# A change to a kernel

A Trainium2 kernel in Tile. Each change is traced through the code before it is run; then its result is given, and at the end why.

## The inputs

From the reference program:

~~~python
D_MODEL = 1024
BATCH = 1
SEQ = 256
DEPTH = 2
N_MIXERS = 2
S5_GROUP = 16
S5_GROUPS = D_MODEL // S5_GROUP
S5_STATE = 64
HEAD_DIM = 64
N_HEADS = D_MODEL // HEAD_DIM
D_ATTN = N_HEADS * HEAD_DIM
DILATED_PAIRS = ((128, 1), (512, 4), (2048, 16))
N_DIL_GROUPS = len(DILATED_PAIRS)
ATTN_BLOCK = 128
N_BUCKETS = 32
MAX_DISTANCE = 2048
D_FF = ((8 * D_MODEL // 3 + 127) // 128) * 128
N_EXPERTS = 8
TOP_K = 2
D_FF_EXPERT = 7 * D_MODEL // 2
N_S5_LAYERS = (DEPTH + 1) // 2
N_ATTN_LAYERS = DEPTH // 2
DEEPNORM_ALPHA = (2 * DEPTH) ** 0.25
DEEPNORM_BETA = (8 * DEPTH) ** -0.25
LN_EPS = 1e-5
NEG_INF = -1e30
kernel_name = 'hybrid_s5_dilated_attn_moe_deepnorm'
~~~

The reference program's inputs, by name, type and shape:

~~~text
x: float32 [1, 256, 1024]
s5_w_in: float32 [1, 1024, 1024]
s5_a_re: float32 [1, 64, 64]
s5_a_im: float32 [1, 64, 64]
s5_log_dt: float32 [1, 64]
s5_b_re: float32 [1, 64, 64, 16]
s5_b_im: float32 [1, 64, 64, 16]
s5_c_re: float32 [1, 64, 16, 64]
s5_c_im: float32 [1, 64, 16, 64]
s5_d: float32 [1, 1024]
s5_w_glu: float32 [1, 1024, 2048]
attn_w_qkv: float32 [1, 1024, 9216]
attn_w_o: float32 [1, 1024, 1024]
rel_bias: float32 [32, 16]
ffn_w1: float32 [1, 1024, 2816]
ffn_w3: float32 [1, 1024, 2816]
ffn_w2: float32 [1, 2816, 1024]
moe_w_router: float32 [1, 1024, 8]
moe_w1: float32 [1, 8, 1024, 3584]
moe_w3: float32 [1, 8, 1024, 3584]
moe_w2: float32 [1, 8, 3584, 1024]
ln_g: float32 [2, 2, 1024]
ln_b: float32 [2, 2, 1024]
~~~

## The kernel

This version passes the check below. Parts that the changes do not touch are left out, as marked.

~~~python
import math
from contextlib import ExitStack
import numpy as np
import concourse.bass as bass
import concourse.tile as tile
from concourse import mybir
from concourse._compat import with_exitstack
F32 = mybir.dt.float32
F32R = mybir.dt.float32r
I32 = mybir.dt.int32
U32 = mybir.dt.uint32
ACTF = mybir.ActivationFunctionType
ALU = mybir.AluOpType
AX = mybir.AxisListType
PSUM = bass.MemoryType.PSUM
DRAM = bass.MemoryType.DRAM
D, S, G, P, C, H = 1024, 256, 64, 64, 16, 16
FF, FE, E = 2816, 3584, 8
NFP = FF // 256
NJ = FE // 512
ALPHA = 4.0 ** 0.25
EPS = 1e-5
NEG = -1e30
MAGIC = 12582912.0
NVEC = 9
# ... lines 26 to 33 stand in the diff
    def __init__(self, nc, seq, raw, pairs):
        self.nc, self.seq = nc, seq
        self.free, self.pairs = list(raw), list(pairs)
        self.loaded, self.ready = {}, {}
        self.nload = self.nsplit = self.cur = 0
        self.last, self.gone = [], []
        self.load()
    def cuts(self, i, tail):
        if i == 0:
            return [lambda q, c=c: q[:, 1024 * c:1024 * c + 1024] for c in range(2)]
        if i < len(self.seq) - tail:
            return [lambda q: q]
        return [lambda q, c=c: q.rearrange("p (f c) -> p f c", c=1024)[:, :, 512 * c:512 * c + 512] for c in range(2)]
    def load(self):
        while self.free and self.nload < len(self.seq):
# ... lines 49 to 53 left out
            t = self.free.pop(0)
# ... lines 55 to 58 left out
    def add(self, raw=(), pairs=()):
        self.free.extend(raw)
        self.pairs.extend(pairs)
        self.load()
    def split(self, upto, eng=None):
        while self.nsplit in self.loaded and self.nsplit <= upto:
            i = self.nsplit
            _, n, s = self.seq[i]
            if s:
                if not self.pairs:
                    return
                t = self.loaded.pop(i)
                pair = self.pairs.pop(0)
                hi, lo = pair
                for cut in self.cuts(i, 6):
                    t_, h_, l_ = (cut(q[:, 0:n]) for q in (t, hi, lo))
                    self.nc.scalar.copy(out=h_, in_=t_)
                    (eng or self.nc.vector).tensor_tensor(out=l_, in0=t_, in1=h_, op=ALU.subtract)
                self.ready[i] = pair
                self.back(t)
            else:
                self.ready[i] = self.loaded.pop(i)
            self.nsplit += 1
            self.load()
    def retire(self, buf):
        self.gone.append(buf)
        self.free, self.pairs = ([p for p in q if p is not buf] for q in (self.free, self.pairs))
    def back(self, buf):
        if not any(buf is g for g in self.gone):
            (self.pairs if isinstance(buf, tuple) else self.free).append(buf)
    def release(self):
        for p in self.last:
            self.back(p)
        self.last = []
        self.load()
    def take(self):
        self.split(self.cur)
        self.cur += 1
        return self.ready.pop(self.cur - 1)
    def get(self, ahead=9, hold=False, eng=None):
        if not hold:
            self.release()
        self.split(self.cur + ahead, eng)
        p = self.ready.pop(self.cur)
        self.last.append(p)
        self.cur += 1
        return p
@with_exitstack
def trunk(ctx: ExitStack, tc: tile.TileContext, a, out, dbg=None):
    nc = tc.nc
    ctx.enter_context(tc.manual_schedule())
    V, A, T, Q = nc.vector, nc.scalar, nc.tensor, nc.gpsimd
# ... lines 111 to 113 left out
    def pool(name, bufs=1, **k):
        return tc.tile_pool(name=name, bufs=bufs, reuse_waits="tile", **k)
# ... lines 116 to 118 left out
    dram = ctx.enter_context(tc.tile_pool(name="dram", bufs=1, space=DRAM))
    raw = [ring.tile([128, 2048], F32, name=f"raw{i}") for i in range(4)]
    pairs = []
    seq = []
    for i in range(4):
        seq.append((a["w_in"][i], 2048, False))
    for i in range(8):
        seq.append((a["w_glu"][i], 2048, True))
    for i in range(3 * NFP):
        seq.append((a["ffn"][i], 2048, True))
# ... lines 129 to 132 left out
    for i in range(4):
        seq.append((a["w_o"][i], 2048, True))
# ... lines 135 to 141 left out
    moe_seq = []
    for n in range(E * NJ + 1):
        for m, qs in ((n, range(4)), (n - 1, (4, 5))):
            if 0 <= m < E * NJ:
                moe_seq += [(piece(m // NJ, 6 * (m % NJ) + q), 2048, False) for q in qs]
    idn = const.tile([128, 160], F32, name="idn")
    ident, ident4 = idn[:, 0:128], idn[:, 128:160]
    uni = const.tile([128, 256], F32, name="uni")
    lnT = const.tile([128, 4, 2, 8], F32, name="lnT")
    ones, iota = uni[:, 0:128], uni[:, 128:256]
    xT = [act.tile([128, 8, S], F32R, name=f"xT{i}") for i in range(2)]
    s5 = ExitStack()
    sp = s5.enter_context(pool("s5", side="right"))
    pm = s5.enter_context(pool("s5m", side="right"))
    prep = ExitStack()
# ... lines 157 to 162 left out
    A.dma_start(out=x0T[:, 0:4, :], in_=a["xT"][:, 0:4, :])
    A.dma_start(out=x0T[:, 4:8, :], in_=a["xT"][:, 4:8, :])
    A.dma_start(out=bb, in_=a["s5b"])
    A.dma_start(out=idn, in_=a["ident"])
    A.dma_start(out=cc, in_=a["s5c"])
    ws = Stream(nc, seq + moe_seq, raw, pairs)
    A.dma_start(out=uni, in_=a["uni"][:, 0:256])
    A.dma_start(out=lnT, in_=a["lnT"])
# ... lines 171 to 183 left out
        V.scalar_tensor_tensor(out=o, in0=in0, scalar=s, in1=in1, op0=op0, op1=op1)
        return o
    def tt(in0, in1, op, o=None):
        o = tmp() if o is None else o
        V.tensor_tensor(out=o, in0=in0, in1=in1, op=op)
        return o
    M_, A_, S_ = ALU.mult, ALU.add, ALU.subtract
    done = {}
    def expo(z, key):
# ... lines 193 to 196 left out
        n = ts(t, MAGIC + 127.0, S_)
# ... lines 198 to 208 left out
        V.tensor_scalar(out=e, in0=t.bitcast(I32), scalar1=23, scalar2=None, op0=ALU.logical_shift_left)
        yield
        done[key] = stt(p, 1.0, e.bitcast(F32), A_, M_, o=p)
    def sincos(th, key):
        t = ts(th, 2.0 / math.pi, M_, MAGIC, A_)
        yield
        n = ts(t, MAGIC, S_)
# ... lines 216 to 222 left out
        r2 = tt(r, r, M_)
# ... lines 224 to 226 left out
        s = tt(s, r2, M_, o=s)
# ... lines 228 to 230 left out
        s = tt(s, r2, M_, o=s)
        yield
        s = tt(s, r, M_, o=s)
        yield
        s = tt(s, r, A_, o=s)
# ... lines 236 to 238 left out
        c = tt(c, r2, M_, o=c)
# ... lines 240 to 242 left out
        c = tt(c, r2, M_, o=c)
# ... lines 244 to 250 left out
        k = ts(k, MAGIC, S_, o=k)
# ... lines 252 to 281 left out
        V.reciprocal(out=den, in_=den)
# ... lines 283 to 316 left out
        tt(c, c, M_, o=c2)
        stt(s_, 2.0, c, M_, M_, o=sc)
        q = tt(s_, s_, M_, o=sqt)
        yield
        tt(c2, q, S_, o=c2)
# ... lines 322 to 341 left out
    def big(ap):
# ... lines 343 to 360 left out
    tt(mag, mag, M_, o=r2t)
# ... lines 362 to 366 left out
    py = ps.enter_context(pool("ps_y", bufs=2, space=PSUM))
# ... lines 368 to 383 left out
        A.copy(out=uT[:, m:m + 2], in_=pu)
# ... lines 385 to 392 left out
    def place(u, dst, sign=1.0):
        for h in range(2):
            pp = slice(64 * h, 64 * h + 64)
            A.mul(out=dst[pp, ..., C * h:C * h + C], in_=sets[u][0][pp], mul=sign)
    for h in range(2):
        pp = slice(64 * h, 64 * h + 64)
        cs_ = slice(C * h, C * h + C)
        A.copy(out=cpad[pp, 0, :, cs_], in_=cc[pp, 0])
        A.mul(out=cpad[pp, 1, :, cs_], in_=cc[pp, 1], mul=-1.0)
# ... lines 402 to 415 left out
        tt(e, r2t, M_, o=o)
# ... lines 417 to 450 left out
        A.copy(out=rtab[m % 2][:, :, 1:64], in_=r2t[:, 4 * m:4 * m + 4, None].to_broadcast([128, 4, 63]))
# ... lines 452 to 496 left out
    def s5_out(m, p):
# ... lines 498 to 500 left out
        for i in range(4):
            for eo in (1, 0):
                for jj in range(4):
                    r = p[:, i, jj].rearrange("p c t -> p (c t)")
                    q = slice(32 * jj, 32 * jj + 32)
                    T.matmul(y[q, 1, :] if eo else y[q, 0, 1:128], lhsT=cpad[:, 2 - 2 * eo + i // 2, 4 * m + jj, :],
                             rhs=r if eo else r[:, 0:127], start=False, stop=True, tile_position=(0, 32 * jj),
                             skip_group_check=True)
# ... lines 509 to 512 left out
        A.copy(out=gT[0][:, m, :], in_=gt)
# ... lines 514 to 529 left out
        A.mul(out=dd[:, m, :], in_=ident, mul=prm[:, 96 + m:97 + m])
# ... lines 531 to 537 left out
    pairs.extend(tuple(ringp.tile([128, 2048], F32R, name=f"sp{i}_{h}") for h in range(2)) for i in range(2))
    ws.add(pairs=pairs)
# ... lines 540 to 547 left out
        T.matmul(pb_, lhsT=o[:, 384:384 + H], rhs=o[:, 0:384], start=True, stop=True)
        A.copy(out=vs, in_=pb_)
        A.dma_start(out=vecs[:, 3 * i:3 * i + 3, :], in_=vs.rearrange("p (a b) -> p a b", b=128))
# ... lines 551 to 553 left out
    def glu(n, vg, hf, pp, tag):
# ... lines 555 to 558 left out
        for t in range(2):
            for k in range(4):
                kk = 4 * hf + k
                x_ = [g_[:, kk, t * 128:t * 128 + 128] for g_ in gT]
# ... lines 563 to 589 left out
    x1 = [xx[:, D * i:D * i + D] for i in range(2)]
# ... lines 591 to 599 left out
    pairs.append(tuple(ring2.tile([128, 2048], F32R, name=f"sp2_{h}") for h in range(2)))
# ... lines 601 to 603 left out
    ws.add(pairs=pairs[2:] + [pair4])
    lst = work.tile([128, 2, 2, 6], F32, name="lst", bufs=1)
# ... lines 606 to 612 left out
    def residual_steps(t, n, src):
        xs = x1[t][:, n * 512:n * 512 + 512]
        return [lambda: V.scalar_tensor_tensor(out=xs, in0=xs, scalar=ALPHA, in1=src, op0=M_, op1=A_),
                lambda: V.bn_stats(out=lst[:, t, n, :], in_=xs)]
    def ln_power(t):
        mv, q = lmv[:, t, :], lr_[:, t]
        V.bn_aggr(out=mv, in_=lst[:, t])
        V.tensor_scalar(out=q[:, 0:1], in0=mv[:, 1:2], scalar1=EPS, scalar2=None, op0=A_)
        Q.tensor_tensor(out=q[:, 1:2], in0=q[:, 0:1], in1=mhalf, op=ALU.pow)
# ... lines 622 to 624 left out
        V.scalar_tensor_tensor(out=w_, in0=y, scalar=v, in1=y, op0=M_, op1=M_)
        V.tensor_scalar(out=w_, in0=w_, scalar1=-0.5, scalar2=1.5, op0=M_, op1=A_)
        V.tensor_tensor(out=y, in0=y, in1=w_, op=M_)
    def ln_scale(t):
        ln_root(t)
        for n in range(2):
            xs = x1[t][:, n * 512:n * 512 + 512]
# ... lines 632 to 640 left out
    def turned(i, t, tr, lnw=None, plain=None):
        cs = slice(t * 128, t * 128 + 128)
        f_ = lnw.tile([128, 8, 128], F32, tag="lnf", name="lnf") if plain is None else plain[:, :, cs]
        for j in range(5):
            if j < 4:
                g_, b_ = ([lnT[:, i, q, k:k + 1] for k in (j, 4 + j)] for q in range(2))
# ... lines 647 to 668 left out
        A.activation(out=sg, in_=glu_o[n, 1][t], func=ACTF.Sigmoid)
# ... lines 670 to 679 left out
    A.copy(out=sv[0], in_=glu_o[1, 0][0])
    V.tensor_copy(out=sv[1], in_=glu_o[1, 0][1])
# ... lines 682 to 684 left out
    for t in range(2):
        for kk in range(8):
            x_ = [g_[:, kk, t * 128:t * 128 + 128] for g_ in gT]
# ... lines 688 to 694 left out
    last = [None, None, g1[0], None, g1[1], None, g1[2], lambda: ln_power(1), lambda: ln_scale(1)]
# ... lines 696 to 703 left out
    def gated_in(ab):
        sl = fw.tile([128, 2, 256], F32, tag="sl", name="sl")
        A.activation(out=sl, in_=ab[0], func=ACTF.Silu)
        V.tensor_tensor(out=sl, in0=sl, in1=ab[1], op=M_)
        return sl
    def hidden(fp, sl):
        hh = fw.tile([128, 2, 256], F32R, tag="hh", name="hh")
        hl = fw.tile([128, 2, 256], F32R, tag="hl", name="hl")
        A.copy(out=hh, in_=sl)
        V.tensor_tensor(out=hl, in0=sl, in1=hh, op=S_)
# ... lines 714 to 737 left out
    for i, b in enumerate(btab):
        hs = slice(4 * i, 4 * i + 4)
        for cl in range(2):
            pp = slice(64 * cl, 64 * cl + 64)
# ... lines 742 to 754 left out
    for fp in range(1, NFP):
        ab = []
        for i in range(2):
# ... lines 758 to 765 left out
            if fp == 1 and i == 0:
                p_ = ptn.tile([128, 2, 256], F32, tag="tr", name="h0")
                for t in range(2):
                    for f in range(2):
                        T.transpose(p_[:, f, t * 128:t * 128 + 128], h0[:, t, f * 128:f * 128 + 128], ident)
                hidden(0, p_)
        if fp == 1:
            trs.close()
            pacc = accs.enter_context(pool("ps_f", space=PSUM, side="right"))
            acc = [[pacc.tile([128, 512], F32, name=f"facc{t}{n}") for n in range(2)] for t in range(2)]
        hidden(fp, gated_in(ab))
        if fp < NFP - 1:
            w = [q.rearrange("p (f c) -> p f c", c=1024) for q in ws.get()]
# ... lines 779 to 782 left out
    w2 = [[q.rearrange("p (f c) -> p f c", c=1024) for q in ws.get(9, hold=i == 1, eng=Q)] for i in range(2)]
# ... lines 784 to 788 left out
    ln_power(0)
# ... lines 790 to 793 left out
    pvs_ = ExitStack()
    pv = pvs_.enter_context(pool("ps_v", bufs=1, space=PSUM))
    trs = ExitStack()
    ptn = trs.enter_context(pool("ps_n1", bufs=2, space=PSUM))
    lnw = trs.enter_context(pool("lnw1", bufs=1, side="right"))
    ws.retire(pair4)
    ov = [pv.tile([128, 512], F32, tag=f"v{t}", name=f"pv{t}")[:, 0:384] for t in range(2)]
    w = [[q[:, 0:1536].rearrange("p (k c) -> p k c", c=384) for q in ws.get(1 - hf, hold=hf == 1)] for hf in range(2)]
    def values(t, kk, w):
        x_ = [q[:, kk, t * 128:t * 128 + 128] for q in xT]
        for ip, (s_, m_) in enumerate(passes(x_, [q[:, kk % 4, :] for q in w])):
            T.matmul(ov[t], lhsT=s_, rhs=m_, start=(kk == 0 and ip == 0), stop=(kk == 7 and ip == 2))
    for t in range(2):
        weave(turned(1, t, flips(t, ptn), lnw),
              [] if t else after(residual_steps(1, 1, acc[1][1])))
        ws.split(ws.cur + 9 * t, V if t else Q)
        for kk in korder:
            values(t, kk, w[kk // 4])
# ... lines 812 to 815 left out
    for t in range(2):
        dump(f"x2_{t}", x1[t])
    gbs.close()
    xps.close()
    ring4 = ctx.enter_context(pool("ring4", side="right"))
    ws.add([ring4.tile([128, 2048], F32, name=f"raw{i}") for i in range(8, 11)])
    oTs = ExitStack()
    oTp = oTs.enter_context(pool("oT", side="right"))
    oT = [oTp.tile([128, 8, 256], F32R, name=f"oT{i}") for i in range(2)]
    with ExitStack() as e:
        ats, scs = ExitStack(), ExitStack()
        ap_ = ats.enter_context(pool("attn", side="right"))
        aw = ats.enter_context(pool("attnw", bufs=2, side="right"))
        pqk = e.enter_context(pool("ps_qk", bufs=2, space=PSUM))
        psc = scs.enter_context(pool("ps_sc", bufs=2, space=PSUM))
        ptr = scs.enter_context(pool("ps_tr", bufs=1, space=PSUM))
        po = scs.enter_context(pool("ps_o", bufs=1, space=PSUM))
        qT, kT = ([[None] + [ap_.tile([128, 256], F32, name=f"{n}T{i}{g}") for g in (1, 2)] for i in range(2)] for n in "qk")
        qq, kk_ = (ap_.tile([128, 2, 256], F32R, name=n) for n in ("qq", "kk"))
        ql = ap_.tile([128, 256], F32R, name="ql")
        def undilated(o):
            hs = [slice(64 * h2, 64 * h2 + 64) for h2 in range(2)]
            for h2 in range(2):
                A.mul(out=qq[hs[h2], h2, :], in_=o[hs[h2], 0, :], mul=0.125)
            for h2 in range(2):
                A.copy(out=kk_[hs[h2], h2, :], in_=o[hs[h2], 1, :])
            for h2 in range(2):
                V.scalar_tensor_tensor(out=ql[hs[h2], :], in0=o[hs[h2], 0, :], scalar=0.125, in1=qq[hs[h2], h2, :],
                                       op0=M_, op1=S_)
                V.tensor_tensor(out=kk_[hs[1 - h2], h2, :], in0=o[hs[h2], 1, :], in1=kk_[hs[h2], h2, :], op=S_)
                Q.tensor_copy(out=qq[hs[1 - h2], h2, :], in_=qq[hs[h2], h2, :])
        vt = [[ap_.tile([128, 384], F32, name=f"v{i}{t}") for t in range(2)] for i in range(2)]
        def attn_steps(hp):
# ... lines 849 to 851 left out
            def scores(h2, t):
                s = psc.tile([128, 3, 128], F32, tag="sc", name="sc")
                hs = slice(64 * h2, 64 * h2 + 64)
                T.matmul(s[:, 0:3 - t:2 - t, :], lhsT=qq[:, h2, t * 128:t * 128 + 128], rhs=kk_[:, h2, :],
                         start=True, stop=False)
                T.matmul(s[:, 0:3 - t:2 - t, :], lhsT=ql[hs, t * 128:t * 128 + 128], rhs=kk_[hs, h2, :],
                         start=False, stop=True, tile_position=(64 * h2, 0))
                for g in (1, 2):
                    for cl in range(2):
                        c0 = 64 * ((g - 1) ^ cl)
                        cs = slice(t * 128 + 64 * cl, t * 128 + 64 * cl + 64)
                        T.matmul(s[64 * cl:64 * cl + 64, 1 + t, c0:c0 + 64], lhsT=qT[par][g][hs, cs], rhs=kT[par][g][hs, cs],
                                 start=True, stop=True, tile_position=(64 * h2, 64 * cl))
                h = 2 * hp + h2
                lg = aw.tile([128, 384], F32, tag="lg", name="lg", bufs=2)
                m = aw.tile([128, 4], F32, tag="mx", name="mx", bufs=4)
# ... lines 868 to 875 left out
            def flip(h2, t):
# ... lines 877 to 879 left out
                for i in range(3):
                    at = (0, 2, 1)[i] if t == 0 else i
                    T.transpose(p_[:, at, :], pr[h2, t][:, i * 128:i * 128 + 128], ident)
                A.copy(out=pT[h2][:, :, t, :], in_=p_)
            def pvs():
                o = po.tile([128, 256], F32, tag="o", name="o")
                def mm(h2, c0, c1, lhsT, rhs, start, stop):
                    T.matmul(o[64 * h2:64 * h2 + 64, c0:c1], lhsT=lhsT[:, 64 * h2:64 * h2 + 64], rhs=rhs, start=start,
                             stop=stop, tile_position=(0, 64 * h2), skip_group_check=True)
# ... lines 889 to 897 left out
                A.copy(out=oT[0][:, hp, :], in_=o)
                V.tensor_tensor(out=oT[1][:, hp, :], in0=o, in1=oT[0][:, hp, :], op=S_)
# ... lines 900 to 902 left out
            st_ = [at.get(i) for i in range(27)]
# ... lines 904 to 910 left out
        for hp in range(8):
            par = hp % 2
            for g in gorder(hp):
                w = [q.rearrange("p (k c) -> p k c", c=256) for q in ws.get()]
                o = pqk.tile([128, 2, 256], F32, tag="qk", name="qkp")
                for qk in range(2):
                    for k in range(8):
                        w_ = [q[:, k, qk * 128:qk * 128 + 128] for q in w]
                        for ip, (s_, m_) in enumerate(passes(w_, [q[:, k, :] for q in xT])):
                            T.matmul(o[:, qk, :], lhsT=s_, rhs=m_, start=(k == 0 and ip == 0), stop=(k == 7 and ip == 2))
# ... lines 921 to 924 left out
                else:
                    A.mul(out=qT[par][g], in_=o[:, 0, :], mul=0.125)
                    V.tensor_copy(out=kT[par][g], in_=o[:, 1, :])
            if hp:
                ov = [pv.tile([128, 512], F32, tag=f"v{t}", name=f"pv{t}")[:, 0:384] for t in range(2)]
                for hf in range(2):
                    w = [q[:, 0:1536].rearrange("p (k c) -> p k c", c=384) for q in ws.get()]
# ... lines 932 to 937 left out
            if hp in (2, 4, 6):
                ws.add(bts[hp // 2 - 1:hp // 2])
            for t, f in ((0, A.copy), (1, V.tensor_copy)):
# ... lines 941 to 949 left out
        def out_proj(t, n, kk, w):
            x_ = [q[:, kk, t * 128:t * 128 + 128] for q in oT]
            for ip, (s_, m_) in enumerate(passes(x_, [q[:, kk % 4, :] for q in w])):
                T.matmul(wo[n][t], lhsT=s_, rhs=m_, start=(kk == 0 and ip == 0), stop=(kk == 7 and ip == 2))
        for n in range(2):
            w = [q.rearrange("p (k c) -> p k c", c=512) for q in ws.get()]
            for kk in range(4):
                for t in range(2):
                    out_proj(t, n, kk, w)
                    next(prev, None)
        w = [[q.rearrange("p (k c) -> p k c", c=512) for q in ws.get(9, hold=n == 1)] for n in range(2)]
        for kk in range(4, 7):
            for n in range(2):
                out_proj(0, n, kk, w[n])
# ... lines 964 to 968 left out
        ws.add(bts[3:])
        for n in range(2):
            out_proj(0, n, 7, w[n])
        for n in range(2):
            for kk in range(4, 8):
                out_proj(1, n, kk, w[n])
        oTs.close()
        mo = ctx.enter_context(pool("moe", side="right"))
        ring5 = ctx.enter_context(pool("ring5", side="right"))
        rws = ExitStack()
        rw = rws.enter_context(pool("rt", side="right"))
        x3T = rw.tile([128, 8, 256], F32, name="x3T")
        wr = rw.tile([128, 8, 32], F32, name="wr")
        uni2 = rw.tile([128, 136], F32, name="uni2")
        upper, pick = uni2[:, 0:128], uni2[:, 128:136]
        for t_, s_ in ((wr, a["w_router"]), (uni2, a["uni"][:, 256:392])):
            Q.dma_start(out=t_, in_=s_)
        ws.release()
# ... lines 987 to 993 stand in the diff
        r1 = residual_steps(1, 0, wo[0][1])
        r1[0]()
        ln_scale(0)
        r1[1]()
        ptn = e.enter_context(pool("ps_n2", bufs=2, space=PSUM))
        pr_ = e.enter_context(pool("ps_r", space=PSUM))
        by_e, by_i = (mo.tile([128, 8, 8], F32, name=f"by_{q}") for q in "ei")
        mask, rank, gate = (by_e[:, 2 * q:2 * q + 2] for q in range(3))
        cst = mo.tile([128, 32], F32, name="cst")
        Q.dma_start(out=cst, in_=a["uni"][:, 392:424])
# ... lines 1004 to 1018 stand in the diff
            V.tensor_tensor(out=ex, in0=ex, in1=dn, op=M_)
            V.tensor_tensor(out=o1, in0=o1, in1=dn[:, :, None].to_broadcast([128, 2, 8]), op=M_)
            V.tensor_tensor(out=o2, in0=o2, in1=ex[:, :, None].to_broadcast([128, 2, 8]), op=M_)
            V.tensor_tensor(out=gate, in0=o1, in1=o2, op=A_)
        def counts(pp):
            o = pp.tile([128, 8], F32, tag="tt", name="cn")
            for t in range(2):
                T.matmul(o, lhsT=ones, rhs=mask[:, t, :], start=(t == 0), stop=(t == 1))
            V.tensor_copy(out=by_e[:, 6, :], in_=o)
            V.tensor_copy(out=by_e[:, 7, :], in_=cst[:, 0:8])
            V.scalar_tensor_tensor(out=key, in0=o, scalar=8.0, in1=cst[:, 8:16], op0=M_, op1=A_)
            V.tensor_tensor(out=cube[:, 0, 0:7, 0:7], in0=key[:, None, 1:8].to_broadcast([128, 7, 7]),
                            in1=key[:, 1:8, None].to_broadcast([128, 7, 7]), op=ALU.is_gt)
            V.tensor_copy(out=place, in_=cst[:, 16:24])
            V.tensor_reduce(out=place[:, 1:8], in_=cube[:, 0, 0:7, 0:7], axis=AX.X, op=A_)
        def order():
            V.tensor_tensor(out=by_i, in0=place[:, None, :].to_broadcast([128, 8, 8]),
                            in1=cst[:, 16:24][:, :, None].to_broadcast([128, 8, 8]), op=ALU.is_equal)
            V.tensor_tensor(out=cube, in0=by_e[:, :, None, :].to_broadcast([128, 8, 8, 8]),
                            in1=by_i[:, None, :, :].to_broadcast([128, 8, 8, 8]), op=M_)
            V.tensor_reduce(out=by_i, in_=cube, axis=AX.X, op=A_)
            V.tensor_copy(out=cint[:, 0:8], in_=by_i[0:1, 7, :])
            V.tensor_tensor(out=key, in0=by_i[:, 6, :], in1=cst[:, 24:32], op=S_)
            V.tensor_reduce(out=place[:, 0:1], in_=key, axis=AX.X, op=ALU.max)
            V.tensor_scalar(out=place[:, 0:1], in0=place[:, 0:1], scalar1=0.0, scalar2=None, op0=ALU.max)
            V.tensor_copy(out=cint[:, 8:9], in_=place[0:1, 0:1])
            first.extend([0] + [nc.values_load(cint[0:1, i:i + 1], engines=[mybir.EngineType.SP], min_val=0,
                                               max_val=(E - 1) * PIECES) for i in range(1, E)])
            ws.load()
        xh = [q.rearrange("p (t k) c -> p t (k c)", t=2) for q in xT]
# ... lines 1049 to 1055 left out
        def rows(t, hf, pp, tag):
            o = pp.tile([128, 4, 128], F32, tag=tag, name="xb")
            for k in range(4):
                T.transpose(o[:, k, :], x3T[:, 4 * hf + k, t * 128:t * 128 + 128], ident)
            xbs[t, hf] = o.rearrange("p a b -> p (a b)")
        def parts(t, hf):
            c = slice(512 * hf, 512 * hf + 512)
            A.copy(out=xh[0][:, t, c], in_=xbs[t, hf])
            V.tensor_tensor(out=xh[1][:, t, c], in0=xbs[t, hf], in1=xh[0][:, t, c], op=S_)
        def logits(t):
            cs = slice(t * 128, t * 128 + 128)
            for kk in range(2):
                for q in range(4):
                    T.matmul(lgq[32 * q:32 * q + 32, cs], lhsT=wr[:, 4 * kk + q, :], rhs=x3T[:, 4 * kk + q, cs],
                             start=(kk == 0), stop=(kk == 1), tile_position=(0, 32 * q))
            V.tensor_copy(out=lgs[:, cs], in_=lgq[:, cs])
            T.matmul(lgp[:, t, :], lhsT=lgs[:, cs], rhs=pick, start=True, stop=True)
# ... lines 1073 to 1076 left out
        weave(turned(2, 0, flips(0, ptn), None, x3T),
              [None, r[0], None, r[1], lambda: ln_power(1), lambda: logits(0), lambda: rows(0, 0, pqk, "qk"),
               lambda: ln_scale(1), lambda: best(0), lambda: rows(0, 1, pqk, "qk")])
        tr = flips(1, ptn)
        ws.add([xx])
        ws.retire(xx)
# ... lines 1083 to 1087 left out
        V.tensor_tensor(out=o1, in0=nrv, in1=idx[:, :, 0:1].to_broadcast([128, 2, 8]), op=ALU.is_equal)
        V.tensor_tensor(out=o2, in0=nrv, in1=idx[:, :, 1:2].to_broadcast([128, 2, 8]), op=ALU.is_equal)
        V.tensor_tensor(out=mask, in0=o1, in1=o2, op=A_)
        parts(0, 1)
        T.matmul(rk.rearrange("p a b -> p (a b)"), lhsT=upper, rhs=mask.rearrange("p a b -> p (a b)"),
                 start=True, stop=True)
        T.matmul(rk[:, 1, :], lhsT=ones, rhs=mask[:, 0, :], start=False, stop=True, skip_group_check=True)
        rows(1, 1, ptn, "tr")
        V.tensor_tensor(out=ex, in0=top[:, :, 1], in1=top[:, :, 0], op=S_)
        A.activation(out=ex, in_=ex, func=ACTF.Exp)
        V.tensor_copy(out=rank, in_=rk)
        one_hots(0, by_e)
        parts(1, 0)
        parts(1, 1)
    rws.close()
    pvs_.close()
    mw = ctx.enter_context(pool("moew"))
# ... lines 1105 to 1157 stand in the diff
                lo, m, oc = ((0, 64, 0), (64, 32, 256))[b]
                for hf in range(2):
# ... lines 1160 to 1171 stand in the diff
                A.copy(out=h_[:, 0:q], in_=p_[:, 0:q])
            def down(n, b):
                ee, j = divmod(n, NJ)
                h_ = hTs[n % 2]
                if b == 0:
                    got[n, 2] = [ws.take() for _ in range(2)]
                    if j == 0:
                        yp[ee] = [pyy.tile([128, 512 // (i + 1)], F32, tag=f"y{i}", name=f"y{i}") for i in range(2)]
                for hf in range(2):
                    w = got[n, 2][hf].rearrange("p (f c) -> p f c", c=1024)
                    for f in range(2):
# ... lines 1183 to 1233 stand in the diff
            for f in gather(0):
# ... lines 1235 to 1248 stand in the diff
                        gated(n, i)
                if n < NS:
                    up(n, 0, 0)
                    if not big:
                        gated(n, 0)
                if 0 < n < NS:
                    flip(n - 1)
                for _ in range(4 if n == 0 else 2):
                    aside()
                if n < NS:
                    up(n, 1, 0)
                    if not big:
                        gated(n, 1)
                if n == NS - 1:
                    if big:
                        rest()
                    if not spare:
                        nc.sync.dma_start(out=ws.free[0], in_=gain_bias(3))
                        spare.extend(ws.free.pop(0).rearrange("p (a b) -> p a b", a=2) for _ in range(2))
                if n > 0:
                    down(n - 1, 0)
                    if n == NS - 1:
                        flip(n)
                    if bigp:
# ... lines 1273 to 1294 stand in the diff
    def final(t, tot):
        gf, ot = spare
        y, w_, m = lr_[:, t, 1:2], lr_[:, t, 2:3], lmv[:, t, 0:1]
        c0 = 768 if t else 512
        for a_, b_ in ((c0, 1024), (0, 512), (512, c0)):
            if a_ == b_:
                continue
            cs = slice(a_, b_)
            xs, os = tot[a_ // 512][:, a_ % 512:(b_ - 1) % 512 + 1], ot[:, t, cs]
            if b_ == 1024:
                A.activation(out=os, in_=xs, func=ACTF.Identity, scale=y, bias=w_)
                Q.tensor_tensor(out=os, in0=os, in1=gf[:, 0, cs], op=M_)
                Q.tensor_tensor(out=os, in0=os, in1=gf[:, 1, cs], op=A_)
            else:
                V.scalar_tensor_tensor(out=os, in0=xs, scalar=m, in1=gf[:, 0, cs], op0=S_, op1=M_)
# ... lines 1310 to 1321 stand in the diff
    bucket = np.where(d < 16, d, np.minimum(big, 31))
    t5 = np.zeros((33, NVEC, 128), np.float32)
    for v in range(NVEC):
        for i in range(127):
            s = 63 - i
            if v < 7:
                off = 4 * s + 3 - v
                ok = 0 <= off <= 128
            else:
                off = 4 * s
                ok = s >= 0 and (v == 7 or s % 4 == 0)
# ... lines 1333 to 1340 left out
    uni[:, 392:424] = np.concatenate([PIECES * e, 7 - e, RANKS, CAPS])
    ident = np.zeros((128, 160), np.float32)
    ident[:, 0:128] = np.eye(128)
    ident[:, 128:160] = i[:, None] % 32 == np.arange(32)[None, :]
    return ident, uni, t5.reshape(33, NVEC * 128)
_ORDER = (4 * np.arange(64)[None, :] + np.arange(4)[:, None]).reshape(-1)
def _layout(i):
# ... lines 1348 to 1358 left out
    o["xT"] = c(x[eo].T.reshape(8, 128, S).transpose(1, 0, 2))
# ... lines 1360 to 1363 left out
    ld = np.repeat(ld.T[:, None, :], P, 1).reshape(128, 32)
    o["s5p"] = c(np.concatenate(gp + [ld, np.asarray(i["s5_d"])[0].reshape(8, 128).T], 1))
# ... lines 1366 to 1382 left out
    ident, uni, t5 = _constants()
    rb = np.concatenate([np.asarray(i["rel_bias"]), np.full((1, H), NEG, np.float32)], 0)
    o["ident"], o["uni"], o["t5"] = ident, uni, np.stack([np.concatenate([t5[:, 384 * n:384 * n + 384], rb], 1) for n in range(3)])
# ... lines 1386 to 1389 left out
    moe = np.empty((E, NJ, 6, 128, 2048), np.float32)
    for e in range(E):
        for j in range(NJ):
# ... lines 1393 to 1395 left out
    moe = moe.reshape(E * PIECES, 128, 2048)
# ... lines 1397 to 1413 left out
~~~

## The check

Each version is built for the chip and then run in the instruction-level simulator with its race detector on. The run must end, and the outputs must be finite and agree with the reference within bounds. A version can fail by a data race, a semaphore race, a deadlock, NaN or inf, wrong values, a read of memory that it has not written, or a refusal by the build. The simulator fills memory that was never written with NaN and refuses most reads of bytes that still belong to an earlier tile. Tile gives a tile its slot at its first write; tiles of one tag take their slots in the order in which the code first writes them, while other ready work may be reordered; a deadlock over slots is found when the kernel is built.

## Change 1, to the kernel above

~~~diff
--- before.py
+++ after.py
@@ -26,8 +26,10 @@
 JV = 20
 GM = (7, 8)
 PIECES = 6 * NJ
-RANKS = (7, 4, 0, 5, 1, 6, 2, 3)
+RANKS = (7, 4, 0, 5, 1, 2, 3, 6)
 CAPS = tuple(96 if i == 0 or r < 4 else 64 for i, r in enumerate(RANKS))
+GROUPS = ((0,), (1, 2, 3, 4), (5, 6, 7))
+SLOTS = max(sum(CAPS[i] for i in g) for g in GROUPS)
 def gorder(hp):
     return (1, 2, 0) if hp else (0, 1, 2)
 class Stream:
@@ -987,7 +989,7 @@
         ws.pairs = []
         parts.close()
         ring6 = ctx.enter_context(pool("ring6"))
-        ws.add([p.tile([128, 2048], F32, name=f"raw{i}") for p, r in ((ring5, (11, 12)), (ring6, range(13, 19))) for i in r])
+        ws.add([p.tile([128, 2048], F32, name=f"raw{i}") for p, r in ((ring5, (11, 12)), (ring6, range(13, 17))) for i in r])
         residual(0, 0, wo[0][0])
         residual(0, 1, wo[1][0])
         ln_power(0)
@@ -1004,15 +1006,18 @@
         key, place = (mo.tile([128, 8], F32, name=f"key{q}") for q in range(2))
         cube = mo.tile([128, 8, 8, 8], F32, name="cube")
         cint = mo.tile([1, 9], I32, name="cint")
-        O = mo.tile([128, 2, 96], F32R, name="O")
+        Ob = mo.tile([128, 2, SLOTS], F32R, name="O")
         Og = mo.tile([128, 2, 96], F32, name="Og")
         o1, o2 = (mo.tile([128, 2, 8], F32, name=f"top{i}") for i in range(2))
         ex, dn = (mo.tile([128, 2], F32, name=f"ex{i}") for i in range(2))
         nrv = iota[:, None, 0:8].to_broadcast([128, 2, 8])
-        def one_hots(i, src=by_i):
-            for t in range(2):
-                V.tensor_scalar(out=O[:, t, :], in0=iota[:, 0:96], scalar1=src[:, 2 + t, i:i + 1],
-                                scalar2=src[:, t, i:i + 1], op0=ALU.is_equal, op1=M_)
+        def one_hots(g, src=by_i):
+            c = 0
+            for i in GROUPS[g]:
+                for t in range(2):
+                    V.tensor_scalar(out=Ob[:, t, c:c + CAPS[i]], in0=iota[:, 0:CAPS[i]],
+                                    scalar1=src[:, 2 + t, i:i + 1], scalar2=src[:, t, i:i + 1], op0=ALU.is_equal, op1=M_)
+                c += CAPS[i]
         def gates():
             V.tensor_scalar(out=dn, in0=ex, scalar1=1.0, scalar2=None, op0=A_)
             V.reciprocal(out=dn, in_=dn)
@@ -1105,53 +1110,54 @@
     yw = mw.tile([128, 1024], F32, name="yw")
     sls = [mw.tile([128, 384], F32, name=f"sl{i}") for i in range(2)]
     hTs = [mw.tile([128, 3, 128], F32, name=f"h{i}") for i in range(2)]
-    OTs = [mw.tile([128, 2, 128], F32, name=f"OT{i}") for i in range(2)]
-    xes = [mw.tile([128, 8, 96], F32, name=f"xe{i}") for i in range(2)]
-    def experts(ws, pas):
-        caps = [96] * E if pas else CAPS
+    ywp = [mw.tile([128, 1024], F32R, name=f"yw{i}") for i in "hl"]
+    OTs = [mw.tile([128, 2, 128], F32R, name=f"OT{i}") for i in range(2)]
+    OTg = mw.tile([128, 2, 128], F32, name="OTg")
+    xes = [mw.tile([128, 8, sum(CAPS[i] for i in g)], F32, name=f"xe{g[0]}") for g in GROUPS[1:]]
+    xes.insert(0, xes[1][:, :, 0:CAPS[0]])
+    def experts(ws, pas, pyy):
         if pas:
-            if pas == 1:
-                V.tensor_tensor(out=by_i[:, 2:4, :], in0=by_i[:, 2:4, :], in1=cst[:, None, 24:32].to_broadcast([128, 2, 8]), op=S_)
-            else:
-                V.tensor_scalar(out=by_i[:, 2:4, :], in0=by_i[:, 2:4, :], scalar1=-96.0, scalar2=None, op0=A_)
+            V.tensor_tensor(out=by_i[:, 2:4, :], in0=by_i[:, 2:4, :], in1=cst[:, None, 24:32].to_broadcast([128, 2, 8]), op=S_)
         with ExitStack() as e:
             pa = e.enter_context(pool(f"ps_a{pas}", bufs=1, space=PSUM))
-            pto = e.enter_context(pool(f"ps_to{pas}", bufs=1, space=PSUM))
-            pyy = e.enter_context(pool(f"ps_y{pas}", bufs=1, space=PSUM))
+            pto = None if pas else e.enter_context(pool("ps_to", bufs=1, space=PSUM))
             ptt = e.enter_context(pool(f"ps_tt{pas}", bufs=2, space=PSUM))
             NS = E * NJ
             side, yp, got, ob = [], {}, {}, {}
             def aside():
                 if side:
                     side.pop(0)()
-            def gather(ee):
-                cap, x_ = caps[ee], xes[ee % 2]
+            def gather(g):
+                c, x_, o_ = sum(CAPS[i] for i in GROUPS[g]), xes[g], Ob
+                nk = 1 if g else 2
                 def step(kk):
-                    pp, tag = (pa, f"a{kk // 2}") if ee == 0 and kk % 2 else (ptt, "tt")
-                    o = pp.tile([128, 2, 96], F32, tag=tag, name="gx")
-                    for k2 in range(2):
-                        k = 2 * kk + k2
+                    pp, tag = (pa, f"a{kk // 2}") if g == 0 and kk % 2 else (ptt, "tt")
+                    o = pp.tile([128, nk * c], F32, tag=tag, name="gx").rearrange("p (a b) -> p a b", a=nk)
+                    for k2 in range(nk):
+                        k = nk * kk + k2
                         for t in range(2):
                             for hl in range(2):
-                                T.matmul(o[:, k2, 0:cap], lhsT=xh[hl][:, t, k * 128:k * 128 + 128], rhs=O[:, t, 0:cap],
+                                T.matmul(o[:, k2], lhsT=xh[hl][:, t, k * 128:k * 128 + 128], rhs=o_[:, t, 0:c],
                                          start=(t == 0 and hl == 0), stop=(t == 1 and hl == 1))
-                    (V.tensor_copy if kk % 2 else A.copy)(out=x_[:, 2 * kk:2 * kk + 2, 0:cap], in_=o[:, :, 0:cap])
-                return [lambda kk=kk: step(kk) for kk in range(4)]
+                    (V.tensor_copy if kk % 2 else A.copy)(out=x_[:, nk * kk:nk * kk + nk], in_=o)
+                return [lambda kk=kk: step(kk) for kk in range(8 // nk)]
             def back(ee):
-                cap = caps[ee]
+                cap, last = CAPS[ee], ee == E - 1 and not pas
                 for t in range(2):
                     V.tensor_scalar(out=Og[:, t, :], in0=iota[:, 0:96], scalar1=by_i[:, 2 + t, ee:ee + 1],
-                                    scalar2=by_i[:, 4 + t, ee:ee + 1], op0=ALU.is_equal, op1=M_)
+                                    scalar2=by_i[:, (4 if last else 0) + t, ee:ee + 1], op0=ALU.is_equal, op1=M_)
                 o = ptt.tile([128, 2, 128], F32, tag="tt", name="ot")
                 for t in range(2):
                     T.transpose(o[0:cap, t, :], Og[:, t, 0:cap], ident)
-                A.copy(out=OTs[ee % 2][0:cap], in_=o[0:cap])
+                A.copy(out=(OTg if last else OTs[ee % 2])[0:cap], in_=o[0:cap])
             def tiles(o, oc, lhsT, rhs, n, c, start, stop):
                 for g in range(128 // n):
                     T.matmul(o[n * g:n * g + n, oc:oc + c], lhsT=lhsT, rhs=rhs[:, c * g:c * g + c], start=start, stop=stop,
                              tile_position=(0, n * g), skip_group_check=True)
             def up(n, i, b):
-                x_ = xes[n // NJ % 2]
+                ee = n // NJ
+                g = [q for q in range(3) if ee in GROUPS[q]][0]
+                x_, x0 = xes[g], sum(CAPS[q] for q in GROUPS[g] if q < ee)
                 if b == 0:
                     got[n, i] = [ws.take() for _ in range(2)]
                     ob[n, i] = pa.tile([128, 384], F32, tag=f"a{i}", name=f"a{i}")
@@ -1160,12 +1166,12 @@
                     w = got[n, i][hf].rearrange("p (k c) -> p k c", c=512)
                     for k in range(4):
                         kk = 4 * hf + k
-                        tiles(ob[n, i], oc, x_[:, kk, lo:lo + m], w[:, k, :], m, 4 * m, not b and kk == 0, kk == 7)
-                    if b or caps[n // NJ] == 64:
+                        tiles(ob[n, i], oc, x_[:, kk, x0 + lo:x0 + lo + m], w[:, k, :], m, 4 * m, not b and kk == 0, kk == 7)
+                    if b or CAPS[n // NJ] == 64:
                         ws.back(got[n, i][hf])
                         ws.load()
             def flip(n):
-                h_, q = hTs[n % 2], 3 if caps[n // NJ] > 64 else 2
+                h_, q = hTs[n % 2], 3 if CAPS[n // NJ] > 64 else 2
                 p_ = ptt.tile([128, 3, 128], F32, tag="tt", name="ht")
                 for i in range(q):
                     T.transpose(p_[:, i, :], sls[n % 2][:, i * 128:i * 128 + 128], ident)
@@ -1183,51 +1189,21 @@
                         s_ = h_[:, 2, 64 * hf + 32 * f:64 * hf + 32 * f + 32] if b else h_[:, f, 64 * hf:64 * hf + 64]
                         tiles(yp[ee][b], 0, s_, w[:, f, :], 64 >> b, 512 >> b, j == 0 and hf == 0 and f == 0,
                               j == NJ - 1 and hf == 1 and f == 1)
-                    if b or caps[ee] == 64:
+                    if b or CAPS[ee] == 64:
                         ws.back(got[n, 2][hf])
                         ws.load()
-            def rows_of(ee, y, i):
-                (A.copy if i else V.tensor_copy)(out=yw[0:64, 512 * i:512 * i + 512], in_=y[0][64 * i:64 * i + 64, :])
-                if caps[ee] > 64:
-                    for g in (2 * i, 2 * i + 1):
-                        (V.tensor_copy if i else A.copy)(out=yw[64:96, 256 * g:256 * g + 256], in_=y[1][32 * g:32 * g + 32, :])
-            def spread(ee, t, i, o, start):
-                c = caps[ee]
-                T.matmul(o, lhsT=OTs[ee % 2][0:c, t, :], rhs=yw[0:c, 512 * i:512 * i + 512], start=start, stop=True,
-                         skip_group_check=not start)
             def scatter(ee, t, i, o):
-                spread(ee, t, i, o, True)
-                xs = x1[t][:, i * 512:i * 512 + 512]
-                if ee == 0 and not pas:
-                    V.scalar_tensor_tensor(out=xs, in0=xs, scalar=ALPHA, in1=o, op0=M_, op1=A_)
-                else:
-                    V.tensor_tensor(out=xs, in0=xs, in1=o, op=A_)
-            tot = {}
-            def carry(i):
-                tot[i] = pto.tile([128, 512], F32, tag=f"t{i}", name="tot")
-                T.matmul(tot[i], lhsT=ident, rhs=x1[0][:, 512 * i:512 * i + 512], start=True, stop=True)
-            def end_steps(ee, y):
+                c, xs = CAPS[ee], x1[t][:, i * 512:i * 512 + 512]
+                for q in range(2):
+                    T.matmul(o, lhsT=OTs[ee % 2][0:c, t, :], rhs=ywp[q][0:c, 512 * i:512 * i + 512], start=(q == 0), stop=(q == 1))
+                V.scalar_tensor_tensor(out=xs, in0=o, scalar=by_i[:, 4 + t, ee:ee + 1], in1=xs, op0=M_, op1=A_)
+            def out_steps(ee, y):
+                c = CAPS[ee]
                 for i in range(2):
                     rows_of(ee, y, i)
-                for i in range(2):
-                    spread(ee, 0, i, tot[i], False)
-                    V.bn_stats(out=lst[:, 0, i, :], in_=tot[i])
-                ln_power(0)
-                for i in range(2):
-                    scatter(ee, 1, i, pa.tile([128, 512], F32, tag=f"a{i}", name="so"))
-                    V.bn_stats(out=lst[:, 1, i, :], in_=x1[1][:, 512 * i:512 * i + 512])
-                    if i == 0:
-                        final_root(0)
-                ln_power(1)
-                final(0, tot)
-                final_root(1)
-                final(1, [x1[1][:, 512 * i:512 * i + 512] for i in range(2)])
-                for i in range(2):
-                    A.copy(out=x1[0][:, 512 * i:512 * i + 512], in_=tot[i])
-            def out_steps(ee, y):
-                for i in range(2):
-                    rows_of(ee, y, i)
-                return [lambda i=i, t=t: scatter(ee, t, i, pto.tile([128, 512], F32, tag=f"t{t}", name="so"))
+                A.copy(out=ywp[0][0:c], in_=yw[0:c])
+                V.tensor_tensor(out=ywp[1][0:c], in0=yw[0:c], in1=ywp[0][0:c], op=S_)
+                return [lambda i=i, t=t: scatter(ee, t, i, (ptt if pas else pto).tile([128, 512], F32, tag="tt" if pas else f"t{t}", name="so"))
                         for i in range(2) for t in range(2)]
             if pas:
                 one_hots(0)
@@ -1235,14 +1211,14 @@
                 f()
             side.extend([lambda: back(0)] if pas else [gates, lambda: counts(ptt), order, lambda: back(0)])
             def gated(n, i):
-                c, sl = 384 if caps[n // NJ] > 64 else 256, sls[n % 2]
+                c, sl = 384 if CAPS[n // NJ] > 64 else 256, sls[n % 2]
                 if i == 0:
                     A.activation(out=sl[:, 0:c], in_=ob[n, 0][:, 0:c], func=ACTF.Silu)
                 else:
                     V.tensor_tensor(out=sl[:, 0:c], in0=sl[:, 0:c], in1=ob[n, 1][:, 0:c], op=M_)
             for n in range(NS + 1):
                 ee, j = divmod(n, NJ)
-                big, bigp = (0 <= m < NS and caps[m // NJ] > 64 for m in (n, n - 1))
+                big, bigp = (0 <= m < NS and CAPS[m // NJ] > 64 for m in (n, n - 1))
                 def rest():
                     for i in range(2):
                         up(n, i, 1)
@@ -1273,22 +1249,22 @@
                         down(n - 1, 1)
                     if (n - 1) % NJ == NJ - 1:
                         pe = (n - 1) // NJ
-                        if pe < E - 1:
+                        if pe < E - 1 or pas:
                             side.extend(out_steps(pe, yp.pop(pe)))
-                        else:
-                            end_steps(pe, yp.pop(pe))
                 if big and n < NS - 1:
                     rest()
-                if ee == E - 1 and j == 3:
-                    side.extend([lambda: carry(0), lambda: carry(1)])
                 if n == 5 and not pas:
                     for t in range(2):
                         Q.tensor_tensor(out=x1[t], in0=xh[0][:, t, :], in1=xh[1][:, t, :], op=A_)
+                        A.mul(out=x1[t], in_=x1[t], mul=ALPHA)
+                if j == 1 and ee in (0, 2):
+                    g_ = gather(1 + ee // 2)
+                    side.extend([lambda q=1 + ee // 2, f=g_[0]: (one_hots(q), f()), *g_[1:]])
                 if j == 1 and ee + 1 < E:
-                    g_ = gather(ee + 1)
-                    side.extend([lambda q=ee + 1, f=g_[0]: (one_hots(q), f()), *g_[1:], lambda q=ee + 1: back(q)])
+                    side.append(lambda q=ee + 1: back(q))
             while side:
                 aside()
+            return yp.get(E - 1)
     def final_root(t):
         ln_root(t)
         V.scalar_tensor_tensor(out=lr_[:, t, 2:3], in0=lmv[:, t, 0:1], scalar=-1.0, in1=lr_[:, t, 1:2], op0=M_, op1=M_)
@@ -1310,12 +1286,43 @@
                 V.scalar_tensor_tensor(out=os, in0=os, scalar=y, in1=gf[:, 1, cs], op0=M_, op1=A_)
         for a_, b_ in ((0, 512), (512, 768), (768, 1024)) if t else ((0, 512), (512, 1024)):
             nc.sync.dma_start(out=out[t, :, a_:b_], in_=ot[:, t, a_:b_])
+    def rows_of(ee, y, i):
+        (A.copy if i else V.tensor_copy)(out=yw[0:64, 512 * i:512 * i + 512], in_=y[0][64 * i:64 * i + 64, :])
+        if CAPS[ee] > 64:
+            for g in (2 * i, 2 * i + 1):
+                (V.tensor_copy if i else A.copy)(out=yw[64:96, 256 * g:256 * g + 256], in_=y[1][32 * g:32 * g + 32, :])
     spare = []
-    experts(ws, 0)
-    over = nc.values_load(cint[0:1, 8:9], min_val=0, max_val=256)
-    for pas in (1, 2):
-        with tc.If(over > 96 * (pas - 1)):
-            experts(Stream(nc, moe_seq, ws.free, []), pas)
+    with ExitStack() as e:
+        last = experts(ws, 0, e.enter_context(pool("ps_y0", space=PSUM)))
+        over = nc.values_load(cint[0:1, 8:9], min_val=0, max_val=256)
+        with tc.If(over > 0):
+            for pas in (1, 2):
+                with ExitStack() as e1:
+                    experts(Stream(nc, moe_seq, ws.free, []), pas, e1.enter_context(pool(f"ps_y{pas}", space=PSUM)))
+        pe = e.enter_context(pool("ps_e", space=PSUM))
+        tot, so = ([pe.tile([128, 512], F32, name=f"{n}{i}") for i in range(2)] for n in ("tot", "so"))
+        for i in range(2):
+            T.matmul(tot[i], lhsT=ident, rhs=x1[0][:, 512 * i:512 * i + 512], start=True, stop=False)
+        c = CAPS[E - 1]
+        def spread(t, i, o):
+            T.matmul(o, lhsT=OTg[0:c, t, :], rhs=yw[0:c, 512 * i:512 * i + 512], start=t == 1, stop=True)
+        for i in range(2):
+            rows_of(E - 1, last, i)
+        for i in range(2):
+            spread(0, i, tot[i])
+            V.bn_stats(out=lst[:, 0, i, :], in_=tot[i])
+        ln_power(0)
+        for i in range(2):
+            xs = x1[1][:, 512 * i:512 * i + 512]
+            spread(1, i, so[i])
+            V.tensor_tensor(out=xs, in0=xs, in1=so[i], op=A_)
+            V.bn_stats(out=lst[:, 1, i, :], in_=xs)
+            if i == 0:
+                final_root(0)
+        ln_power(1)
+        final(0, tot)
+        final_root(1)
+        final(1, [x1[1][:, 512 * i:512 * i + 512] for i in range(2)])
 def _constants():
     d = np.arange(256)
     big = 16 + (np.log(np.maximum(d, 1) / 16) / math.log(2048 / 16) * 16).astype(np.int64)
~~~

### Trace

1. Hunks in order.
- Constants: `RANKS` is permuted, `CAPS` follows, and `GROUPS` and `SLOTS` are new.
- ring6: six raw tiles become four.
- `O` [128,2,96] becomes `Ob` [128,2,SLOTS], and `one_hots` fills a whole group.
- moew: adds `ywp`, `OTg` and wider `xes`. `OTs` becomes F32R, and group 0 aliases a slice of `xes`.
- `experts`: `pyy` is passed in, `pto` exists only in pass 0, and `gather` works by group. `back` builds a mask one-hot. `up` takes an offset `x0`.
- `scatter` applies the gate after two F32R products. `carry` and `end_steps` are removed.
- Loop: `x1` is scaled at n == 5, and the side queue is changed.
- Tail: one `If` around two passes, then the final expert and LayerNorm after it, in pool `ps_e`.

2. Constants. With ranks (7,4,0,5,1,2,3,6), `CAPS` = (96,64,96,64,96,96,96,64). The groups sum to 96, 320 and 256, so `SLOTS` = 320. The host's `uni[:, 392:424]` uses the same names, so `place`, `by_i` and the overflow test follow. Is three-pass capacity enough? A 96 slot covers 288, against at most 256 tokens. The 64 slots hold ranks 4, 5 and 6 of the other seven. With 512 assignments, a fifth largest count is at most 102, below 192. Subtracting `cst[24:32]` before each extra pass matches what the previous pass handled. Closed.

3. `Ob` before its first read. `one_hots(0, by_e)` writes columns 0:96 for both t, and `gather(0)` reads `o_[:, t, 0:c]` with c = 96. Group 1 writes 0:64, 64:160, 160:224 and 224:320, and reads 0:320. Group 2 writes 0:256 and reads 0:256. `iota` has 128 columns and at most 96 are used. No unwritten column is read.

4. `xes`. The list is first [xe1 of 320, xe5 of 256]. `xes.insert(0, xes[1][:, :, 0:CAPS[0]])` makes entry 0 a view of xe5. Does group 2's gather destroy expert 0's input? It is queued at n = 15, while expert 0's last `up` is at n = 6. Emission order is right and the dependency is on the same tile. Offsets for group 1 are 0, 64, 160, 224; expert 4 reads 224 + 64 + 32 = 320, exactly the end. Group 2 offsets are 0, 96, 192; expert 7 reads to 256. Bounds hold.

5. Gather tiles. nk*c is 192, 320 or 256 fp32, within a 512-column bank. With nk = 1, `range(8 // nk)` gives eight steps, each copying [128,1,c]. In group 0, kk = 1 and 3 use a0 and a1, as before.

6. Side queue, two calls per n after four at n = 0. At n = 0: gates, counts, order, back(0). At the end of n = 1, eight gather steps and back(1) are queued. The steps run in n = 2..5 and back(1) at n = 6. Expert 1's first `up` is at n = 7, so all of xe1 is written. At the end of n = 7 the four scatters of expert 0 are queued and run at n = 8 and 9; back(2) runs at n = 10 and reuses `OTs[0]` after them. Middle trip: at the end of n = 15 the queue is two scatters of expert 1, eight steps and back(3), eleven entries. n = 16 to 20 take ten and n = 21 takes back(3), before expert 3's scatters at n = 29. Group 2 is needed at n = 35. Last: back(7) is queued at n = 50 and runs by n = 52, before the loop ends at 56. No consumer precedes its producer.

7. `x1`. At n = 5 GpSimd writes x1 from xh, then ScalarE multiplies by ALPHA; the first scatter is at n = 8. Could weights still sit in `xx`, which holds x1? The ring has two tiles fewer, so xx receives an earlier piece and is consumed earlier. `retire` keeps it from returning.

8. Gate. `OTs` now carries by_i[:, t] (mask) and scatter multiplies by by_i[:, 4+t]. Expert 7 in pass 0 uses the gate inside `OTg`, fp32, and later adds without a multiply. Passes 1 and 2 write `OTs` only, so `OTg` survives the `If`. `ywp[0]` and `ywp[1]` cover 0:c, and yw rows 64:96 are written when c is 96. Both F32R operands agree in dtype. Scatter's VectorE op has one PSUM tensor, `o`, which the Trainium skill's PSUM page permits (at most one).

9. PSUM banks. Pass 0: y 2, a 2, t 2, tt 2 = 8. Passes 1 and 2: the outer y 2 (holding `last`), inner y 2, a 2, tt 2 = 8. `pto` is None there and scatter uses tag tt. Tail: 2 + 4 = 6. All fit.

10. Last expert. Its cap is 64, so `big` is false at n = 55. `gated` runs directly and `up(...,0)` returns its tiles. At n = 56 `down(55, 0)` finishes y0 and returns its weights, with `bigp` false. `rows_of(7, ...)` reads only y[0], so the unwritten y[1] is not touched. `yp.get(7)` gives the tile pair in pass 0; in later passes it was popped and the result is unused. `spare` is filled in pass 0 only, from two free tiles, and later streams copy `ws.free` without them.

11. Tail accumulation. `tot[i]` gets start=True with ident, then `spread(0, ...)` with start=False; each has its own bank. `so[i]` starts fresh with t = 1. VectorE reads `tot[i]` after stop. `final` reads tot by ScalarE and VectorE; GpSimd touches only `os` and `gf`, in SBUF. After the `If`, x1 lacks only expert 7's share from pass 0, which the tail adds.

12. SBUF growth: xes +12288, ywp +8192, OTg +1024, Ob +1792 = 23296; ring6 −16384; net +6912 bytes. A rough total, if the raw numbering 0..16 covers the ring: 17·8192 = 139264, xx 8192, xT 16384, const 1920, moew 39936, moe about 6300, giving about 212000. The Trainium skill's SBUF page gives about 208 KiB usable, 212992 bytes. It fits narrowly, but several pool lines are left out, so the total cannot be formed exactly.

13. Weighing. Data flow, order, banks and indices close. The riskiest new access is the xe5 alias of group 0, closed by group 2's gather being queued only at n = 15. The remaining risk is SBUF space, which the printed lines do not show exceeded. The forecast is a pass.

Verdict before the run: it passes the check (chance of passing: 72 in 100).

### Result

The version passed the check. It also gave the right result on a Trainium2 chip.

## Why change 1 passed

A near version deadlocked:

~~~text
DeadlockException: Deadlock detected!
Tile so_14369 (needed by I-14370, InstMatmult from kernel.py::1198) is waiting for a slot of tag 'a0' of pool 'ps_a1' (bufs=1); all of that tag's slots are held by a0_14347.
If the tiles on a line above must be live at the same time, raise bufs= for their tag or give some of them another tag.
  line 1415, in kernel: with tile.TileContext(nc) as tc:
~~~

From that version to this one:

~~~diff
--- before.py
+++ after.py
@@ -1204,5 +1204,5 @@
                 A.copy(out=ywp[0][0:c], in_=yw[0:c])
                 V.tensor_tensor(out=ywp[1][0:c], in0=yw[0:c], in1=ywp[0][0:c], op=S_)
-                return [lambda i=i, t=t: scatter(ee, t, i, (pa if pas else pto).tile([128, 512], F32, tag=f"{'a' if pas else 't'}{t}", name="so"))
+                return [lambda i=i, t=t: scatter(ee, t, i, (ptt if pas else pto).tile([128, 512], F32, tag="tt" if pas else f"t{t}", name="so"))
                         for i in range(2) for t in range(2)]
             if pas:
~~~

The delicate place is the scatter target in passes 1 and 2. The outer `ps_y0` now stays open across the `If`, so its two banks, the inner two of `ps_y1` or `ps_y2`, two of `a` and two of `tt` make eight. `pto` is therefore `None`, and `so` must share a tag.

At n = 15 expert 2 has cap 96, so `up(15, 0, 0)` writes `a0` and `if not big` skips `gated`. The `aside()` calls that follow run scatters of expert 1. `a0` is still live, because `rest()` comes at the end of the trip with `up(n, i, 1)` and then `gated`. A `so` tagged `a0` would wait for a tile whose remaining writes and reads come later in the code. The near version's message says this: `so` waits for tag `a0` of `ps_a1`, held by an `a0` tile. That n = 15 is the first such trip is likely, since the message gives no n.

The line that keeps it right is `(ptt if pas else pto).tile(..., tag="tt" if pas else f"t{t}", ...)`. The `ht`, `ot` and `gx` tiles of `tt` are copied out within the call that fills them, and `so` is read by the adjacent `V.scalar_tensor_tensor`, so none stays live across an `aside()`. The slot rule comes from the message; the lifetimes come from the code.

The trace in hindsight. The forecast was right, but step 9 only counted banks (eight, correct). It noted "scatter uses tag tt" without asking which tiles of a shared tag are live during `aside()`, which is the risk the near version shows. Step 13 named the `xes` alias as riskiest instead; that alias does close.

Step 6 is false in "back(7) is queued at n = 50": it needs j = 1 and ee = 6, so n = 43, and it runs at n = 45 behind two remaining scatters of expert 5. Its conclusion stands.

Step 12 rested on left-out pools; the build settles that the space fits. Step 7's account of `xx` rested on left-out lines and a guess; the pass shows no fault there.

To carry over. When a side job's PSUM tile is moved to a tag shared with the main loop, check at each point where the job is issued whether a tile of that tag is still awaiting writes or reads that come later in the code, as well as counting banks.
